# A change to a kernel

A Trainium2 kernel in Tile for eight cores. Each change is traced through the code before it is run; then its result is given, and at the end why.

## The inputs

From the reference program:

~~~python
D_MODEL = 1024
BATCH = 1
SEQ = 2048
DEPTH = 2
GRID_W = 64
CTX_LEN = 256
EPS = 1e-6
GDN_QK_HEADS = 8
GDN_V_HEADS = 16
GDN_HEAD_DIM = 128
GDN_QK_W = GDN_QK_HEADS * GDN_HEAD_DIM
GDN_V_W = GDN_V_HEADS * GDN_HEAD_DIM
GDN_QKV_W = 2 * GDN_QK_W + GDN_V_W
GDN_IN_W = GDN_QKV_W + GDN_V_W + 4 * GDN_V_HEADS
GDN_CHUNK = 64
LRU_W = D_MODEL
LRU_BLOCKS = 4
LRU_BS = LRU_W // LRU_BLOCKS
RG_C = 8.0
CONV_W = 4
CONV_LEFT = 2
N_GDN = (DEPTH + 1) // 2
N_LRU = DEPTH // 2
kernel_name = "hybrid_gdn_rglru_prefix_dit"
~~~

The reference program's inputs, by name, type and shape, before any split over the cores:

~~~text
x: bfloat16 [1, 2048, 1024]
c: bfloat16 [1, 1024]
ctx: bfloat16 [1, 256, 1024]
c_ctx: bfloat16 [1024]
mod_w: bfloat16 [2, 1024, 3072]
mod_b: bfloat16 [2, 3072]
norm_g: bfloat16 [2, 1024]
gdn_w_in: bfloat16 [1, 1024, 6208]
gdn_conv: bfloat16 [1, 4, 4096]
gdn_a_log: bfloat16 [1, 2, 16]
gdn_dt_bias: bfloat16 [1, 2, 16]
gdn_norm_g: bfloat16 [1, 128]
gdn_w_out: bfloat16 [1, 2048, 1024]
lru_w_in: bfloat16 [1, 1024, 2048]
lru_conv_w: bfloat16 [1, 4, 1024]
lru_conv_b: bfloat16 [1, 1024]
lru_w_r: bfloat16 [1, 2, 4, 256, 256]
lru_b_r: bfloat16 [1, 2, 1024]
lru_w_i: bfloat16 [1, 2, 4, 256, 256]
lru_b_i: bfloat16 [1, 2, 1024]
lru_lambda: bfloat16 [1, 2, 1024]
lru_w_out: bfloat16 [1, 1024, 1024]
final_g: bfloat16 [1024]
~~~

## The kernel

This version passes the check below. Parts that the changes do not touch are left out, as marked.

~~~python
# ... lines 1 to 6 stand in the diff
ACT = mybir.ActivationFunctionType
OP = mybir.AluOpType
ALL = ("core_a", "core_b", "hbm")
RG = [list(range(8))]
EPS = 1e-6
# ... lines 12 to 17 stand in the diff
def _bwd_chunk(n):
    return 1 - n if n < 2 else 19 - n
def _rev(t, a, b):
    return t[:, b : (a - 1 if a else None) : -1]
def kernel(tc, ins, outs):
    nc = tc.nc
# ... lines 24 to 26 left out
    pid = nc.sync.partition_id()
# ... lines 28 to 53 left out
    from contextlib import ExitStack
    es = ExitStack()
    cp = es.enter_context(tc.tile_pool(name="const", bufs=1))
    psA = es.enter_context(tc.tile_pool(name="psA", bufs=5, space=PS))
    psS = es.enter_context(tc.tile_pool(name="psS", bufs=3, space=PS))
    def PA(dt=F, n=512):
        return psA.tile([128, n], dt, name="pa", tag="pa")
    def PG():
        return psA.tile([128, 4, 128], F, name="pg", tag="pa")
    def PSq():
        return psS.tile([128, 4, 128], F, name="pq", tag="pq")
# ... lines 65 to 95 left out
    def rows(src):
        return src.rearrange("a (b p) -> (a b) p", p=128)
    nc.scalar.dma_start(out=P0[0:8, :], in_=rows(ins["c"][:]))
    nc.scalar.dma_start(out=P0[8:16, :], in_=ins["c_ctx"][:].rearrange("(b p) -> b p", p=128))
    nc.scalar.dma_start(out=P0[16:22, :], in_=rows(ins["mod_b"][:]))
    nc.scalar.dma_start(out=P0[22:38, :], in_=rows(ins["norm_g"][:]))
# ... lines 102 to 104 left out
    pt0 = PA(BF, 1024)
    nc.tensor.transpose(pt0[:, 0:128], P0[:], IDN)
    nc.vector.tensor_copy(Pc[:], pt0[:, 0:128])
    kk_p = es.enter_context(tc.tile_pool(name="kk", bufs=1))
    o_acc = kk_p.tile([128, NCH, 2, 128], BF, name="o_acc", tag="kA")
    zs = kk_p.tile([128, 2, NCH * 128], BF, name="zs", tag="kB")
    qT = kk_p.tile([128, NCH, 128], BF, name="qT", tag="kC")
    xT = kk_p.tile([128, 8, OWN], BF, name="xT")
    g4 = kk_p.tile([128, NCH, 4], F, name="g4")
    lw = es.enter_context(tc.tile_pool(name="lw", bufs=1))
    es1 = ExitStack()
    gp = es1.enter_context(tc.tile_pool(name="gdn", bufs=1))
    kvt = gp.tile([128, NCH, 3, 128], BF, name="kvt")
    ktok = kvt[:, :, 0, :]
# ... lines 119 to 122 left out
    kqs = gp.tile([128, NCH, 128], BF, name="kqs")
    rk2 = gp.tile([128, NCH], F, name="rk2")
    qbd = []
    for i in range(NQB):
        t = gp.tile([128, 16, 2, 128], BF, name=f"qbd{i}")
        nc.gpsimd.memset(t[:], 0.0)
        qbd.append(t)
    Sst = [gp.tile([128, 4, 128], BF, name=f"S{i}") for i in range(2)]
# ... lines 131 to 134 left out
    neg_eg = gp.tile([128, NCH, 4], F, name="neg_eg")
    kds = gp.tile([128, NCH, 4], F, name="kds")
    glx = gp.tile([128, NCH, 4], F, name="glx")
    es2 = ExitStack()
    wp = es2.enter_context(tc.tile_pool(name="win", bufs=1, side="right"))
    Wg = lw.tile([128, 8, 768], BF, name="Wg", tag="Wg")
# ... lines 141 to 143 left out
    win = ins["gdn_w_in"][0].rearrange("(k p) c -> p k c", p=128)
    hT = lw.tile([128, 8, NCH * 128], BF, name="hT", tag="big")
    diag0 = wp.tile([128, 4, 4, 128], BF, name="diag0")
    es3 = ExitStack()
    xp = es3.enter_context(tc.tile_pool(name="xp", bufs=3))
    xl = ins["x"][0].rearrange("(n p) d -> p n d", p=128)
    xts = {}
    def load_x(c0, nb):
        xt = xp.tile([128, 4, 1024], BF, name="xt", tag="xt")
        src = ins["ctx"][0].rearrange("(n p) d -> p n d", p=128) if c0 == 0 else xl[:, c0 - 2 : c0 - 2 + nb]
        nc.sync.dma_start(out=xt[:, 0:nb], in_=src)
        xts[c0] = xt
    modws = []
    for l in range(2):
        modw = xp.tile([128, 8, 384], BF, name=f"modw{l}", bufs=1)
        nc.sync.dma_start(out=modw[:], in_=ins["mod_w"][l].rearrange("(k p) c -> p k c", p=128))
        modws.append(modw)
# ... lines 161 to 163 left out
    nc.scalar.activation(sct[:], Pc[:, 0:16], ACT.Tanh, scale=0.5)
# ... lines 165 to 168 left out
    pmod = PA()
    first = True
    for l in range(2):
        for t in range(3):
            o0 = t * 4 + l * 2
            for k in range(8):
                nc.tensor.matmul(pmod[:, o0 : o0 + 2], lhsT=modws[l][:, k, t * 128 : t * 128 + 128], rhs=scb[:, k, :], start=first, stop=(k == 7), skip_group_check=True)
                first = False
    mymod = cp.tile([128, 3, 2, 2], F, name="mymod")
    mb = Pc[:, 16:22].rearrange("p (l t) -> p t l", l=2).unsqueeze(3).broadcast_to([128, 3, 2, 2])
# ... lines 179 to 181 left out
    with tc.collective(replica_groups=RG, shared_outs=[modall[:]], sems=1) as cc:
        (recv,) = cc.sems
        inc = cc.remote_dma_broadcast_einops(modall[:], mymod_f, remote_sem=recv, repeat="R p f -> S p R f")
        cc.wait_inc(recv, inc, acquire=[modall[:]])
    with tc.issue_after(mmi.ins):
        nc.vector.memset(Wg[:, :, 0:1], 0.0)
    nc.sync.dma_start(out=Wg[:, :, 0:128], in_=win[:, :, bass.ds(pid * 128, 128)])
    nc.sync.dma_start(out=Wg[:, :, 128:256], in_=win[:, :, bass.ds(1024 + pid * 128, 128)])
    nc.sync.dma_start(out=Wg[:, :, 256:512], in_=win[:, :, bass.ds(2048 + pid * 256, 256)])
    gc_d = ins["gdn_conv"][0]
    gcv = gc_d[:, 0:2048].rearrange("j (s c) -> s j c", s=2)
    for sg in range(2):
        nc.sync.dma_start(out=P2[4 * sg : 4 * sg + 4, :], in_=gcv[sg][:, bass.ds(pid * 128, 128)])
    nc.sync.dma_start(out=P2[8:12, :], in_=gc_d[:, bass.ds(2048 + pid * 256, 128)])
    nc.sync.dma_start(out=P2[12:16, :], in_=gc_d[:, bass.ds(2176 + pid * 256, 128)])
# ... lines 197 to 199 left out
    nc.sync.dma_start(out=P2[16:17, :], in_=ins["gdn_norm_g"][:])
    nc.sync.dma_start(out=P1[32:64, :], in_=rows(ins["lru_conv_w"][0]))
    nc.sync.dma_start(out=P1[64:72, :], in_=rows(ins["lru_conv_b"][:]))
    nc.sync.dma_start(out=P1[72:88, :], in_=rows(ins["lru_b_r"][0]))
# ... lines 204 to 222 left out
    def GATE(l, v, m):
        return MOD[:, 16 + m, 2 * l + v : 2 * l + v + 1]
# ... lines 225 to 231 left out
    rp = es2.enter_context(tc.tile_pool(name="raw", bufs=2, side="right"))
    def hblk(blk):
# ... lines 234 to 245 left out
        sl = slice(c0, c0 + nb)
# ... lines 247 to 251 left out
        for k in range(8):
# ... lines 253 to 257 left out
            dst = hT[:, k, c0 * 128 : (c0 + nb) * 128]
# ... lines 259 to 263 left out
    def inproj(chunks, early=False):
# ... lines 265 to 279 left out
        for m in range(4):
            ps = PI()
            for k in range(8):
                nc.tensor.matmul(ps[:, 0 : hi - lo], lhsT=Wg[:, k, m * 128 : m * 128 + 128], rhs=hT[:, k, lo:hi], start=(k == 0), stop=(k == 7))
            nc.any.tensor_copy(raw[:, m, a0 : a0 + hi - lo], ps[:, 0 : hi - lo])
# ... lines 285 to 287 left out
        for m in (1, 2, 3, 0):
            ps = PI()
            for j in range(4):
                nc.tensor.matmul(ps[:, 0:n], lhsT=diag0[:, m, j, :], rhs=raw[:, m, j : j + n], start=(j == 0), stop=(j == 3))
            th = rp.tile([128, 384], BF, name="th")
            tanh_i.append(nc.scalar.activation(th[:, 0:n], ps[:, 0:n], ACT.Tanh, scale=0.5))
            if m == 0:
                dst = qT[:, c0 : c0 + nb, :].rearrange("p c t -> p (c t)")
            elif m == 1:
                dst = kT[:, 0:nb, :].rearrange("p c t -> p (c t)")
            else:
                dst = vT[:, m - 2, 0:n]
            nc.vector.scalar_tensor_tensor(dst, th[:, 0:n], 1.0, ps[:, 0:n], OP.add, OP.mult)
            yield
        for i, c in enumerate(chunks):
# ... lines 303 to 310 left out
            nc.vector.reciprocal(rk2[:, c : c + 1], sk[:])
            nc.gpsimd.tensor_tensor(irk[:, c : c + 1], sk[:], powh[:, 0:1], OP.pow)
            nc.vector.tensor_copy(kvt[:, c].rearrange("p a d -> p (a d)"), pt[:, 0:384])
            nc.gpsimd.tensor_tensor(vtok[:, c], vtok[:, c], irk[:, c : c + 1].unsqueeze(2).broadcast_to([128, 2, 128]), OP.mult)
# ... lines 315 to 317 left out
            nc.vector.scalar_tensor_tensor(kkf[:, c, :], pk[:, 0, :], rk2[:, c : c + 1], NDIAG, OP.mult, OP.mult)
            nc.scalar.activation(kqs[:, c, :], pk[:, 1, :], ACT.Copy, scale=rk2[:, c : c + 1])
# ... lines 320 to 323 left out
    def zproj(chunks):
        c0, n = chunks[0], len(chunks) * 128
        t0 = c0 * 128
        for m in range(2):
            ps = PA()
            for k in range(8):
                nc.tensor.matmul(ps[:, 0:n], lhsT=Wg[:, k, 512 + m * 128 : 640 + m * 128], rhs=hT[:, k, t0 : t0 + n], start=(k == 0), stop=(k == 7))
            th = rp.tile([128, 384], BF, name="th")
            tanhs.append(nc.scalar.activation(th[:, 0:n], ps[:, 0:n], ACT.Tanh, scale=0.5))
            nc.vector.scalar_tensor_tensor(zs[:, m, t0 : t0 + n], th[:, 0:n], 1.0, ps[:, 0:n], OP.add, OP.mult)
# ... lines 334 to 344 left out
    def both(a, b):
        la = lb = True
        while la or lb:
# ... lines 348 to 350 left out
    def dpart(g):
        while not d_free(g):
            yield
        n0, G = GN[g]
        D = dp.tile([128, 4, 4, 128], BF, name="D", bufs=3)
        Ds[g] = D
        for i in range(G):
# ... lines 358 to 361 left out
            nc.tensor.matmul(pd[:], lhsT=nsT3[0:108, u, :], rhs=E3[0:108, jn : jn + 4].unsqueeze(2).broadcast_to([108, 4, 128]), start=False, stop=False, skip_group_check=True)
            for s in range(4):
                nc.tensor.matmul(pd[:, s, :], lhsT=E3[0:108, jn + s : jn + s + 1].broadcast_to([108, 128]), rhs=gcT3[0:108, u, :], start=False, stop=True, skip_group_check=True)
            nc.scalar.activation(D[:, i], pd[:], ACT.Exp)
            yield
    def vpart(g):
        n0, G = GN[g]
        D = Ds[g]
        vdf = dp.tile([128, 4, G, 32], BF, name="vdf", tag="vdf")
        vdb = dp.tile([128, 2, G, 32], BF, name="vdb", tag="vdb")
        b0, b1 = sorted((_bwd_chunk(n0), _bwd_chunk(n0 + G - 1)))
        for i in range(4):
            q = slice(32 * i, 32 * i + 32)
            kf = kkf[q, n0 : n0 + G, q].unsqueeze(2).broadcast_to([32, G, 2, 32])
            kb = _rev(kkf[q], b0, b1)[:, :, q].unsqueeze(2).broadcast_to([32, G, 2, 32])
            nc.vector.tensor_tensor(vdf[q, 0:2].rearrange("p s g c -> p g s c"), D[q, 0:G, 0:2, q], kf, OP.mult)
            nc.vector.tensor_tensor(vdb[q].rearrange("p s g c -> p g s c"), D[q, 0:G, 2:4, q], kb, OP.mult)
# ... lines 379 to 392 left out
    def back(g, eng):
# ... lines 394 to 398 left out
        for j in range(14, 0, -1):
            w = 15 - j
            eng.tensor_tensor(tmp[0:NB, 0:j, 0:w], xin[0:NB, 0:j, j : j + 1].broadcast_to([NB, j, w]), X[0:NB, j : j + 1, j + 1 : 16].broadcast_to([NB, j, w]), OP.mult)
# ... lines 402 to 414 left out
    def group_a(g, eng):
        yield from dpart(g)
        yield from vpart(g)
        yield from back(g, eng)
    def idle(k):
        for _ in range(k):
            yield
    def until(f):
        while not f():
            yield
    v_done = set()
    def mark(g):
        v_done.add(g)
        yield
    def back2(g):
        yield from back(g, nc.gpsimd)
# ... lines 431 to 436 left out
    def pair(t, n):
        a, b = n, _bwd_chunk(n)
        st = b - a
        e = b + (1 if st > 0 else -1)
        return t[:, a : (e if e >= 0 else None) : st]
    def step(g, n):
        n0, G = GN[g]
        i = n - n0
        D = Ds[g]
        cf, cb_ = n, _bwd_chunk(n)
# ... lines 447 to 449 left out
        Q16 = qb[:, i : 4 * G : G, 0, :]
        T16 = qb[:, i : 4 * G : G, 1, :]
        def d4(t):
            return t.rearrange("p (d h) c -> p d h c", d=2)
        def b4(t):
# ... lines 455 to 472 stand in the diff
            nc.tensor.matmul(pz2[:], lhsT=IDN, rhs=T16, start=True, stop=False, skip_group_check=True)
        for s in range(4):
            nc.tensor.matmul(pz2[:, s, :], lhsT=Q16[:, s, :], rhs=zt[:, s], start=(s == 0 and n < 6), stop=True, skip_group_check=True)
        QT = sq.tile([128, 4, 128], BF, name="QT")
        if n >= 6:
            nc.scalar.copy(QT[:], pz2[:])
        else:
            nc.vector.tensor_tensor(QT[:], pz2[:], T16, OP.add)
        pz3 = PG()
        for s in range(4):
# ... lines 483 to 492 stand in the diff
        py = PG()
        for s in range(4):
            nc.tensor.matmul(py[:, s, :], lhsT=Vo[:, s], rhs=QT[:, s, :], start=(s == 0), stop=True, skip_group_check=True)
        yt = sq.tile([128, 4, 128], BF, name="yt")
        nc.scalar.copy(yt[:], py[:])
# ... lines 498 to 503 stand in the diff
            if pe_add:
                nc.tensor.matmul(pq[:], lhsT=IDN, rhs=Qd[:], start=True, stop=False, skip_group_check=True)
            for s in range(4):
                nc.tensor.matmul(pq[:, s, :], lhsT=yt[:, s], rhs=cur[s], start=(s == 0 and not pe_add), stop=True, skip_group_check=True)
            if pe_add:
                nc.scalar.copy(Qn[:], pq[:])
# ... lines 510 to 514 left out
        for s in range(4):
            nc.tensor.matmul(pw[:, s, :], lhsT=Ke[:, s], rhs=cur[s], start=(s == 0), stop=True, skip_group_check=True)
        wT = sq.tile([128, 4, 128], BF, name="wT")
        nc.scalar.copy(wT[:], pw[:])
        qd = sq.tile([128, 4, 128], BF, name="qd")
        nc.vector.tensor_tensor(d4(qd[:]), d4(ebc[:]), b4(qT), OP.mult)
        yield
        S0, S1 = Sst[n % 2], Sst[(n + 1) % 2]
        pv = PSq()
# ... lines 524 to 527 left out
        ysb = sq.tile([128, 4, 128], BF, name="ysb")
        nc.scalar.copy(ysb[:], pv[:])
        yield
        pS = PSq()
        for s in range(4):
            nc.tensor.matmul(pS[:, s, :], lhsT=Kd[:, s], rhs=ysb[:, s], start=(s == 0), stop=True, skip_group_check=True)
        for s in range(4):
            nc.vector.scalar_tensor_tensor(S1[:, s], S0[:, s], glx[:, n, s : s + 1], pS[:, s, :], OP.mult, OP.add)
        po = PSq()
        for s in range(4):
            nc.tensor.matmul(po[:, s, :], lhsT=S0[:, s], rhs=qd[:, s], start=(s == 0), stop=False, skip_group_check=True)
        for s in range(4):
            nc.tensor.matmul(po[:, s, :], lhsT=ysb[:, s], rhs=Pt[:, s], start=False, stop=True, skip_group_check=True)
        yield
        second = (n == 1) or (n >= 10)
        if second:
            nc.vector.tensor_tensor(pair(o_acc, n), d4(po[:]), pair(o_acc, n), OP.add)
        else:
            nc.scalar.copy(pair(o_acc, n), d4(po[:]))
        yield
    zall = ([0, 1], [2, 3, 4], [5, 6, 7], [8, 9, 10], [11, 12, 13], [14, 15], [16, 17])
    def onorm(ca, cb2):
        sel = slice(ca, cb2 + 1, cb2 - ca)
        oq = fp.tile([128, 2, 2, 128], BF, name="oq")
        nc.vector.tensor_tensor(oq[:], o_acc[:, sel], o_acc[:, sel], OP.mult)
        q2 = fp.tile([128, 2, 128], BF, name="q2")
        nc.scalar.activation(q2[:], qT[:, sel, :], ACT.Square, scale=0.256)
        yield
        pn = PG()
        nc.tensor.matmul(pn[:], lhsT=ones_b[:], rhs=oq[:].rearrange("p a h t -> p (a h) t"), start=True, stop=False, skip_group_check=True)
        for c in range(2):
            nc.tensor.matmul(pn[:, 2 * c : 2 * c + 2], lhsT=ones_b[:], rhs=q2[:, c : c + 1, :].broadcast_to([128, 2, 128]), start=False, stop=True, skip_group_check=True)
        rs = fp.tile([128, 2, 2, 128], F, name="rs")
        rsf = rs[:].rearrange("p a h t -> p (a h) t")
        with tc.issue_after(pre6.ins):
            nc.scalar.activation(rsf, pn[:], ACT.Ln, bias=eps_on[:], scale=1.0 / 128)
        rsb = fp.tile([128, 2, 2, 128], BF, name="rsb")
        nc.scalar.activation(rsb[:], rs[:], ACT.Exp, scale=-0.5)
        yield
        fo = rsb
        nc.vector.tensor_tensor(fo[:], o_acc[:, sel], rsb[:], OP.mult)
        yield
        for a, c in enumerate((ca, cb2)):
# ... lines 571 to 581 stand in the diff
        for _ in g:
            pass
    def mix(a, b, ra=1, rb=1):
        live = [True, True]
        while any(live):
            for q, (g, r_) in enumerate(((a, ra), (b, rb))):
                for _ in range(r_):
                    if live[q] and next(g, "end") == "end":
                        live[q] = False
    def chain(*gs):
        for g in gs:
            yield from g
    pab = PA()
# ... lines 595 to 600 left out
    run(hblk([0, 1]))
    run(hblk([2, 3, 4, 5]))
# ... lines 603 to 609 left out
    run(hblk([14, 15, 16, 17]))
# ... lines 611 to 618 left out
    with tc.issue_after(tanh_i[-1].ins):
        preg = nc.scalar.preload_act_table_set("natural_log_exp_and_others")
    gt = es3.enter_context(tc.tile_pool(name="gates", bufs=1))
# ... lines 622 to 626 left out
    with tc.issue_after(preg.ins):
# ... lines 628 to 632 left out
    def f8(t):
        return t[:].rearrange("p a b c -> p (a b c)").unsqueeze(1).broadcast_to([128, NCH, 8])
# ... lines 635 to 640 left out
    with tc.issue_after(preg.ins):
# ... lines 642 to 645 left out
    with tc.issue_after(preg.ins):
        nc.scalar.activation(lamn[:], lamn[:], ACT.Exp)
    lz = gt.tile([128, NCH, 8], F, name="lz")
    nc.scalar.activation(lz[:], ez[:], ACT.Ln, bias=onec[:])
    sp4 = cp.tile([128, 16], F, name="sp4")
    nc.scalar.activation(sp4[:], lamn[:], ACT.Ln, bias=onec[:])
# ... lines 652 to 660 left out
    for kd, dst in ((0, g4), (1, lbs)):
        src = lz[:].rearrange("p c (d k h) -> p c d k h", d=2, k=2)
        nc.vector.tensor_copy(dst[:, :, 0:2], src[:, :, 0, kd, :])
        nc.vector.tensor_copy(dst[:, 0:2, 2:4], src[:, 1::-1, 1, kd, :])
        nc.vector.tensor_copy(dst[:, 2:18, 2:4], src[:, 17:1:-1, 1, kd, :])
    pcs = PA()
# ... lines 667 to 680 left out
    nc.scalar.activation(kds[:].rearrange("p n s -> p (n s)"), kdt[:], ACT.Exp)
    nc.scalar.activation(glx[:].rearrange("p n s -> p (n s)"), gtot[:], ACT.Exp)
    nc.vector.tensor_scalar(neg_eg[:].rearrange("p n s -> p (n s)"), egt[:], -1.0, None, OP.mult)
    def split_T(srcf, parts, dstT):
        st = gt.tile([128, 2, parts, 36], BF, name="spl", tag="spl", bufs=2)
        cur = srcf
        for i in range(parts):
            s3 = cur.rearrange("p (u c) -> p u c", u=2)
            nc.vector.tensor_copy(st[:, :, i, :], s3)
            if i + 1 < parts:
                nx = gt.tile([128, NCH * 4], F, name="nx", tag="nx", bufs=2)
# ... lines 692 to 694 left out
        for u in range(2):
            pt = PA(BF, 1024)
# ... lines 697 to 702 left out
    pte = PA(BF, 1024)
# ... lines 704 to 708 left out
    dp = es1.enter_context(tc.tile_pool(name="dp", bufs=2, reuse_waits="tile"))
    sq = es1.enter_context(tc.tile_pool(name="seq", bufs=2, reuse_waits="tile"))
    mix(group_a(0, nc.gpsimd), inproj([16, 17], True), 1, 2)
    run(inproj([4, 5], True))
    run(inproj([14, 15], True))
    run(dpart(1))
    run(vpart(1))
    with tc.issue_after(xin_dma[1].ins):
        group_b(0)
    mix(inproj([6, 7], True), chain(idle(4), back(1, nc.gpsimd)))
# ... lines 719 to 721 left out
    def tail():
        yield from inproj([8, 9])
        yield from inproj([10, 11])
        ip_done.append(1)
        fillers.append(chain(vpart(2), dpart(3), vpart(3), idle(2), back2(2), back2(3), until(lambda: 4 in v_done), back2(4)))
        fillers.append(chain(idle(8), dpart(4), vpart(4), idle(6), mark(4)))
        for blk in zall:
# ... lines 729 to 736 stand in the diff
            pt = PA(BF, 1024)
            sl = slice(m * 128, m * 128 + 128)
            nc.tensor.transpose(pt[:, 0:128], xo_t[:, 0, sl], IDN)
            nc.tensor.transpose(pt[:, 128:256], xo_t[:, 1, sl], IDN)
            nc.tensor.transpose(pt[:, 256:294], xo_t[0:38, 2, sl], IDN[0:38, 0:38])
            nc.any.tensor_copy(xT[:, m, 2:258], pt[:, 0:256])
            nc.any.tensor_copy(xT[:, m, 0:2], pt[:, 256:258])
            nc.any.tensor_copy(xT[:, m, 258:294], pt[:, 258:294])
            yield
    def wload():
        for _ in range(6):
            yield
        wo0_d = ins["gdn_w_out"][0].rearrange("(k p) c -> p k c", p=128)
        for k in range(4):
            nc.gpsimd.dma_start(out=Wo0[:, 4 * k : 4 * k + 4], in_=wo0_d[:, 4 * k : 4 * k + 4])
            yield
        xcr = ins["x"][0].rearrange("(r c) d -> c r d", c=64)
        for c in range(8):
            nc.sync.dma_start(out=xo_t[32 * (c % 4) : 32 * (c % 4) + 32, c // 4, :], in_=xcr[bass.ds(pid * 8 + c, 1), :, :].rearrange("a r d -> (a r) d"))
            if c % 2 == 1:
                yield
        nc.sync.dma_start(out=xo_t[0:2, 2, :], in_=xcr[bass.ds((pid * 8 + 63) % 64, 1), 30:32, :].rearrange("a r d -> (a r) d"))
        nc.sync.dma_start(out=xo_t[2:3, 2, :], in_=xcr[bass.ds((pid * 8 + 8) % 64, 1), 0:1, :].rearrange("a r d -> (a r) d"))
        cx = ins["ctx"][0]
        nc.sync.dma_start(out=xo_t[3:5, 2, :], in_=cx[bass.ds((pid * 32 + 254) % 256, 2), :])
        nc.sync.dma_start(out=xo_t[5:37, 2, :], in_=cx[bass.ds(pid * 32, 32), :])
        nc.sync.dma_start(out=xo_t[37:38, 2, :], in_=cx[bass.ds((pid * 32 + 32) % 256, 1), :])
# ... lines 764 to 769 stand in the diff
    nstep = 0
    z = tail()
    zdone = False
    norms = []
# ... lines 774 to 781 stand in the diff
            n = L[0]
# ... lines 783 to 792 stand in the diff
            if L[2] == 3 and n in (5, 9):
                b_want.append(grp[n] + 2)
        while b_want and b_want[0] in a_fin:
            b_done.add(b_want[0])
            group_b(b_want.pop(0))
        for _ in range(0 if zdone else (4 if not ip_done else tick % 2)):
            if next(z, "end") == "end":
                zdone = True
                es2.close()
                Wo0 = lw.tile([128, 16, 1024], BF, name="Wo0", tag="big")
# ... lines 803 to 814 stand in the diff
                fillers.append(chain(onorm(0, 1), ctx_halo()))
                fillers.append(wload())
                break
        for q in (fillers, norms):
# ... lines 819 to 846 stand in the diff
                    nc.gpsimd.dma_start(out=Wri[:, 1, d], in_=ins["lru_w_i"][0][d].rearrange("n (k p) c -> p n k c", p=128))
        nc.gpsimd.dma_start(out=Wo1[:], in_=ins["lru_w_out"][0].rearrange("(k p) c -> p k c", p=128))
        nc.gpsimd.dma_start(out=gbc[:], in_=ins["final_g"][:].unsqueeze(0).broadcast_to([128, 1024]))
    diag1 = lw2.tile([128, 8, 4, 128], BF, name="diag1")
    for m in range(8):
        for j in range(4):
# ... lines 853 to 866 stand in the diff
    for m in range(8):
        nc.tensor.matmul(pnf[:, 0:OWN], lhsT=ones_b[:], rhs=x1q[:, m], start=(m == 0), stop=(m == 7))
    rs1 = hp.tile([128, OWN], F, name="rs1")
    nc.scalar.activation(rs1[:], pnf[:, 0:OWN], ACT.Ln, bias=epst[:], scale=1.0 / 1024)
    nc.scalar.activation(rs1[:], rs1[:], ACT.Exp, scale=-0.5)
    h1 = hp.tile([128, 8, OWN], BF, name="h1")
    for m in range(8):
        nc.vector.tensor_tensor(h1[:, m], x1T[:, m], rs1[:], OP.mult)
        nc.scalar.activation(h1[:, m, 0:HALO], h1[:, m, 0:HALO], ACT.Identity, bias=SHIFT(1, 0, m), scale=SCALE(1, 0, m))
        nc.vector.tensor_scalar(h1[:, m, HALO:OWN], h1[:, m, HALO:OWN], SCALE(1, 1, m), SHIFT(1, 1, m), OP.mult, OP.add)
    xb = hp.tile([128, 8, OWN], BF, name="xb")
    xc = kk_p.tile([128, 8, 288], BF, name="xc", tag="kC")
    hbr = cp.tile([128, 32], F, name="hbr")
    nc.vector.tensor_scalar(hbr[:], Pm[:, 72:104], 0.5, None, OP.mult)
    gp2 = es.enter_context(tc.tile_pool(name="gp2", bufs=2, reuse_waits="tile"))
    avbv = lw.tile([128, 2, 2, 8, 288], F, name="avbv", tag="big")
    av = avbv[:, 0]
    bv = avbv[:, 1]
    tl = bv
    thi = kk_p.tile([128, 2, 8, 288], BF, name="thi", tag="kB")
    rsum = cp.tile([128, 2, 2, 8], F, name="rsum")
    def xpart(nblk):
        mp = slice(2 * nblk, 2 * nblk + 2)
# ... lines 890 to 896 stand in the diff
        for sl in (slice(258, 259), slice(OWN - 1, OWN)):
            nc.vector.tensor_scalar(xb[:, mp, sl], xb[:, mp, sl], owt[:, 1:2], None, OP.mult)
        for m in (2 * nblk, 2 * nblk + 1):
            ps = PSq().rearrange("p a b -> p (a b)")
            for j in range(4):
                nc.tensor.matmul(ps[:, 0:256], lhsT=diag1[:, m, j, :], rhs=xb[:, m, j : j + 256], start=(j == 0), stop=False, skip_group_check=True)
                nc.tensor.matmul(ps[:, 256:288], lhsT=diag1[:, m, j, :], rhs=xb[:, m, HALO + j : HALO + j + 32], start=False, stop=(j == 3), skip_group_check=True)
            nc.vector.tensor_scalar(xc[:, m], ps[:, 0:288], Pm[:, 64 + m : 65 + m], None, OP.add)
    lasts = []
    def gpart(nblk):
        for m in (2 * nblk, 2 * nblk + 1):
            mo = m % 2
            for d in range(2):
                e = d * 8 + m
                for gate in range(2):
                    ps = PA()
                    for k in range(2):
                        nc.tensor.matmul(ps[:, 0:288], lhsT=Wri[:, gate, d, nblk, k, mo * 128 : mo * 128 + 128], rhs=xc[:, 2 * nblk + k], start=(k == 0), stop=(k == 1))
                    bb = hbr[:, gate * 16 + e : gate * 16 + e + 1]
                    if gate == 0:
                        thr = gp2.tile([128, 288], F, name="thr", bufs=3)
                        nc.scalar.activation(thr[:], ps[:, 0:288], ACT.Tanh, bias=bb, scale=0.5, accum_out=rsum[:, d, 1, m : m + 1])
                        nc.vector.tensor_reduce(rsum[:, d, 0, m : m + 1], thr[:, 256:288], mybir.AxisListType.X, OP.add)
                        nc.scalar.activation(av[:, d, m], thr[:], ACT.Exp, bias=nsp4[:, e : e + 1], scale=nsp4[:, e : e + 1])
                        lasts.append(nc.scalar.activation(tl[:, d, m], thr[:], ACT.Tanh, bias=sp4[:, e : e + 1], scale=sp4[:, e : e + 1]))
                    else:
                        lasts.append(nc.scalar.activation(thi[:, d, m], ps[:, 0:288], ACT.Tanh, bias=bb, scale=0.5))
                a2 = gp2.tile([128, 288], F, name="a2")
# ... lines 925 to 947 stand in the diff
    summ = hp.tile([128, 2, 2, 8, 2], F, name="summ")
    for seg in range(2):
# ... lines 950 to 976 stand in the diff
        Aq = gp2.tile([128, 8, 2, 8], F, name="Aq")
        Hq = gp2.tile([128, 8, 2, 8], F, name="Hq")
        for s in range(2):
            rs_ = slice(None) if d == 0 else slice(None, None, -1)
            nc.vector.tensor_copy(Aq[:, :, s, :], sv[:, d, 0, :, s, rs_])
# ... lines 982 to 984 left out
        nc.vector.tensor_tensor_scan(st[:].rearrange("p m s -> p (m s)"), Aq[:].rearrange("p m s R -> p (m s R)"), Hq[:].rearrange("p m s R -> p (m s R)"), 0.0, OP.mult, OP.add)
        oh = owt[:, 2 + 16 * d : 18 + 16 * d].unsqueeze(1).broadcast_to([128, 8, 16])
        nc.vector.tensor_tensor(st[:], st[:], oh, OP.mult)
        nc.vector.tensor_reduce(hin[:, d, :], st[:], mybir.AxisListType.X, OP.add)
    for d in range(2):
        e = 0 if d == 0 else 255
# ... lines 991 to 1008 stand in the diff
        for m in range(8):
            o0 = (m % 2) * 256 + t * 128
            nc.vector.scalar_tensor_tensor(x2b[:, m], pos[m // 2][:, o0 : o0 + 128], GATE(1, 0, m), x1T[:, m, 2 + t * 128 : 130 + t * 128], OP.mult, OP.add)
            if m % 4 == 3:
                nc.scalar.activation(x2q[:, m - 3 : m + 1], x2b[:, m - 3 : m + 1], ACT.Square)
        pn = PSq()
        for m in range(8):
            nc.tensor.matmul(pn[:, 0, 0:1], lhsT=x2q[:, m], rhs=ones_b[:, 0:1], start=(m == 0), stop=(m == 7))
        rs2 = hp.tile([128, 1], F, name=f"rs2{t}")
        nc.vector.tensor_scalar(rs2[:], pn[:, 0, 0:1], 1.0 / 1024, EPS, OP.mult, OP.add)
        nc.gpsimd.tensor_tensor(rs2[:], rs2[:], powc[:, 0:1], OP.pow)
        pt = psS.tile([128, 1024], BF, name="ptf", tag="pq")
        for m in range(8):
# ... lines 1022 to 1032 stand in the diff
~~~

## The check

Each version is built for the chip and then run in the instruction-level simulator with its race detector on. The run must end, and the outputs must be finite and agree with the reference within bounds. A version can fail by a data race, a semaphore race, a deadlock, NaN or inf, wrong values, a read of memory that it has not written, or a refusal by the build. The simulator fills memory that was never written with NaN and refuses most reads of bytes that still belong to an earlier tile. Tile gives a tile its slot at its first write; tiles of one tag take their slots in the order in which the code first writes them, while other ready work may be reordered; a deadlock over slots is found when the kernel is built. The race detector takes semaphore waits and drains, with what follows from them, as order. Queue order serves between TensorE's matmuls and transposes, except in the row-tile case below; on another engine it does not order a compute instruction's write after an earlier compute instruction's read, whatever the distance. It also counts as data races, when nothing orders them, two engines on one PSUM bank and 32-partition quadrant, reads included; two matmuls from different row tiles of one tiling mode into one bank and quadrant; and two Pool instructions in which different Q7 cores both read or both write the same 16 partitions, the cores being counted from each operand's start partition. A wait on an engine's compute instruction covers its earlier compute instructions. Most reads of SBUF or PSUM bytes last written under another tensor's name are refused, padding included.

## Change 1, to the kernel above

~~~diff
--- before.py
+++ after.py
@@ -1,6 +1,7 @@
 import numpy as np
 import ml_dtypes
 import concourse.bass as bass
+from concourse.replica_groups import get_cc_xor_peer_info
 from concourse import mybir
 BF = mybir.dt.bfloat16
 F = mybir.dt.float32
@@ -12,6 +13,9 @@
 NCH = 18
 HALO = 259
 OWN = 294
+N1 = 192
+N2 = OWN - N1
+H2 = 67
 def input_shard_spec():
     return {"mod_w": (None, None, ALL), "mod_b": (None, ALL)}
 NQB = 2
@@ -455,18 +459,14 @@
             return pair(t, n).unsqueeze(2).broadcast_to([128, 2, 2, 128])
         Ot = sq.tile([128, 4, 128], BF, name="Ot")
         Vo = sq.tile([128, 4, 128], BF, name="Vo")
-        Pt = sq.tile([128, 4, 128], BF, name="Pt", bufs=3)
         nc.vector.tensor_tensor(d4(Ot[:]), d4(D[:, i]), b4(kk16), OP.mult)
         nc.vector.tensor_tensor(d4(Vo[:]), d4(D[:, i]), b4(kko), OP.mult)
-        (nc.gpsimd if n >= 10 else nc.vector).tensor_tensor(d4(Pt[:]), d4(D[:, i]), b4(kqs), OP.mult)
         yield
         pz = PG()
         for s in range(4):
             nc.tensor.matmul(pz[:, s, :], lhsT=Ot[:, s], rhs=T16[:, s, :], start=(s == 0), stop=True, skip_group_check=True)
         zt = sq.tile([128, 4, 128], BF, name="zt")
         nc.scalar.copy(zt[:], pz[:])
-        Ke = sq.tile([128, 4, 128], BF, name="Ke")
-        nc.gpsimd.tensor_tensor(d4(Ke[:]), b4(ktok), neg_eg[:, n].rearrange("p (d h) -> p d h", d=2).unsqueeze(3).broadcast_to([128, 2, 2, 128]), OP.mult)
         yield
         pz2 = PG()
         if n >= 6:
@@ -483,10 +483,6 @@
             nc.tensor.matmul(pz3[:, s, :], lhsT=zt[:, s], rhs=Q16[:, s, :], start=(s == 0), stop=True, skip_group_check=True)
         Qd = sq.tile([128, 4, 128], BF, name="Qd")
         nc.vector.tensor_tensor(Qd[:], pz3[:], Q16, OP.add)
-        kds2 = sq.tile([128, 4], F, name="kds2")
-        nc.vector.tensor_tensor(kds2[:].rearrange("p (d h) -> p d h", d=2), kds[:, n].rearrange("p (d h) -> p d h", d=2), pair(rk2, n).unsqueeze(2).broadcast_to([128, 2, 2]), OP.mult)
-        Kd = sq.tile([128, 4, 128], BF, name="Kd", bufs=3)
-        nc.gpsimd.tensor_tensor(d4(Kd[:]), b4(ktok), kds2[:].rearrange("p (d h) -> p d h", d=2).unsqueeze(3).broadcast_to([128, 2, 2, 128]), OP.mult)
         yield
         ebc = sq.tile([128, 4, 128], BF, name="ebc")
         nc.sync.dma_start(out=ebc[:].rearrange("p s t -> p (s t)"), in_=eg_d[n : n + 1].rearrange("n s t -> n (s t)").broadcast_to([128, 512]))
@@ -498,6 +494,17 @@
         yield
         cur = [Qd[:, s, :] for s in range(4)]
         for it in range(3):
+            if it == 0:
+                Ke = sq.tile([128, 4, 128], BF, name="Ke")
+                nc.gpsimd.tensor_tensor(d4(Ke[:]), b4(ktok), neg_eg[:, n].rearrange("p (d h) -> p d h", d=2).unsqueeze(3).broadcast_to([128, 2, 2, 128]), OP.mult)
+            elif it == 1:
+                kds2 = sq.tile([128, 4], F, name="kds2")
+                nc.vector.tensor_tensor(kds2[:].rearrange("p (d h) -> p d h", d=2), kds[:, n].rearrange("p (d h) -> p d h", d=2), pair(rk2, n).unsqueeze(2).broadcast_to([128, 2, 2]), OP.mult)
+                Kd = sq.tile([128, 4, 128], BF, name="Kd")
+                nc.gpsimd.tensor_tensor(d4(Kd[:]), b4(ktok), kds2[:].rearrange("p (d h) -> p d h", d=2).unsqueeze(3).broadcast_to([128, 2, 2, 128]), OP.mult)
+            else:
+                Pt = sq.tile([128, 4, 128], BF, name="Pt")
+                (nc.gpsimd if n >= 10 else nc.vector).tensor_tensor(d4(Pt[:]), d4(D[:, i]), b4(kqs), OP.mult)
             pq = PG()
             Qn = sq.tile([128, 4, 128], BF, name="Qn", tag="Qn", bufs=4)
             pe_add = it < (0 if n < 6 else 1 if n < 10 else 2)
@@ -571,11 +578,15 @@
             for h in range(2):
                 zc = zs[:, h, c * 128 : c * 128 + 128]
                 if c < 2:
-                    dst = sendb[:, 4 * c : 4 * c + 4, h, HALO + 2 : HALO + 34]
+                    dst = sendb2[:, 4 * c : 4 * c + 4, h, H2 + 2 : H2 + 34]
                     nc.gpsimd.tensor_tensor(dst, fo[:, a, h].rearrange("p (S t) -> p S t", S=4), zc.rearrange("p (S t) -> p S t", S=4), OP.mult)
                 else:
                     r0 = 2 * (c - 2)
-                    dst = sendb[:, :, h, 2:258].rearrange("p S (c r) -> p S c r", r=32)[:, :, :, r0 : r0 + 2]
+                    if 4 <= r0 < 28:
+                        dst = sendb1[:, :, h].rearrange("p S (c r) -> p S c r", r=24)[:, :, :, r0 - 4 : r0 - 2]
+                    else:
+                        r8 = r0 if r0 < 4 else r0 - 24
+                        dst = sendb2[:, :, h, 2:66].rearrange("p S (c r) -> p S c r", r=8)[:, :, :, r8 : r8 + 2]
                     eng = nc.gpsimd if (h == 0 and a == 0) else nc.vector
                     eng.tensor_tensor(dst, fo[:, a, h].rearrange("p (r S c) -> p S c r", r=2, S=8), zc.rearrange("p (r S c) -> p S c r", r=2, S=8), OP.mult)
     def run(g):
@@ -729,8 +740,8 @@
             yield from zproj(blk)
     def ctx_halo():
         for h in range(2):
-            nc.vector.tensor_copy(sendb[:, 1:8, h, HALO : HALO + 2], sendb[:, 0:7, h, HALO + 32 : HALO + 34])
-            nc.gpsimd.tensor_copy(sendb[:, 0:7, h, HALO + 34 : HALO + 35], sendb[:, 1:8, h, HALO + 2 : HALO + 3])
+            nc.vector.tensor_copy(sendb2[:, 1:8, h, H2 : H2 + 2], sendb2[:, 0:7, h, H2 + 32 : H2 + 34])
+            nc.gpsimd.tensor_copy(sendb2[:, 0:7, h, H2 + 34 : H2 + 35], sendb2[:, 1:8, h, H2 + 2 : H2 + 3])
         yield
     def xtrans():
         for m in range(8):
@@ -764,6 +775,23 @@
         for _ in range(6):
             yield
         yield from xtrans()
+    def exchange(src, n, o0):
+        dst = rcv[:, o0 : o0 + 16 * n].rearrange("p (S f) -> p S f", S=8)
+        with tc.collective(replica_groups=RG, shared_outs=[dst], sems=1) as cc:
+            (recv,) = cc.sems
+            inc = cc.remote_dma_broadcast_einops(dst, src[:].rearrange("p S h t -> p S (h t)"), remote_sem=recv, rearrange="R p S f -> S p R f")
+            cc.wait_inc(recv, inc, acquire=[dst])
+    def oproj(m, n, o0):
+        ps = PA()
+        for k in range(16):
+            nc.tensor.matmul(ps[:, 0:n], lhsT=Wo0[:, k, m * 128 : m * 128 + 128], rhs=rcv[:, o0 + k * n : o0 + k * n + n], start=(k == 0), stop=(k == 15))
+        return ps
+    def oproj1():
+        for m in range(8):
+            ps = oproj(m, N1, 0)
+            xv = xT[:, m, 2:258].rearrange("p (c r) -> p c r", r=32)[:, :, 4:28]
+            nc.vector.scalar_tensor_tensor(xv, ps[:, 0:N1].rearrange("p (c r) -> p c r", r=24), GATE(0, 0, m), xv, OP.mult, OP.add)
+            yield
     grp = {n: g for g, (n0, G) in enumerate(GN) for n in range(n0, n0 + G)}
     live = []
     tick = 0
@@ -774,8 +802,9 @@
     b_want = []
     b_done = {0, 1}
     fillers = []
-    while nstep < 18 or live or norms or fillers:
-        if nstep < 18 and tick % 4 == 0 and grp[nstep] in b_done:
+    rcv = None
+    while nstep < 18 or live or norms or len(fillers) > 1:
+        if nstep < 18 and tick % 3 == 0 and grp[nstep] in b_done:
             live.append([nstep, step(grp[nstep], nstep), 0])
             nstep += 1
         for L in list(live):
@@ -783,10 +812,10 @@
             if next(L[1], "end") == "end":
                 live.remove(L)
                 if n >= 10:
-                    norms.append(onorm(_bwd_chunk(n), n))
+                    norms.append(chain(onorm(_bwd_chunk(n), n), mark(100 + n)))
                 continue
             L[2] += 1
-            if L[2] == 1:
+            if L[2] == 7:
                 s0_done.add(n)
             if L[2] == 3 and n == 1:
                 b_want.append(2)
@@ -803,12 +832,13 @@
                 es4 = ExitStack()
                 op = es4.enter_context(tc.tile_pool(name="own", bufs=1, reuse_waits="tile"))
                 xo_t = lw.tile([128, 3, 1024], BF, name="xo_t", tag="Wg")
-                sendb = op.tile([128, 8, 2, OWN], BF, name="sendb")
+                sendb1 = op.tile([128, 8, 2, N1], BF, name="sendb1")
+                sendb2 = op.tile([128, 8, 2, N2], BF, name="sendb2")
                 for h in range(2):
-                    nc.gpsimd.memset(sendb[:, 0:1, h, 0:2], 0.0)
-                    nc.gpsimd.memset(sendb[:, 7:8, h, 258:259], 0.0)
-                    nc.gpsimd.memset(sendb[:, 0:1, h, HALO : HALO + 2], 0.0)
-                    nc.gpsimd.memset(sendb[:, 7:8, h, HALO + 34 : HALO + 35], 0.0)
+                    nc.gpsimd.memset(sendb2[:, 0:1, h, 0:2], 0.0)
+                    nc.gpsimd.memset(sendb2[:, 7:8, h, 66:67], 0.0)
+                    nc.gpsimd.memset(sendb2[:, 0:1, h, H2 : H2 + 2], 0.0)
+                    nc.gpsimd.memset(sendb2[:, 7:8, h, H2 + 34 : H2 + 35], 0.0)
                 fp = es4.enter_context(tc.tile_pool(name="fin", bufs=2, reuse_waits="tile"))
                 with tc.issue_after(tanhs[-1].ins):
                     pre6 = nc.scalar.preload_act_table_set("natural_log_exp_and_others")
@@ -819,28 +849,30 @@
             for g in list(q[:3]):
                 if next(g, "end") == "end":
                     q.remove(g)
+        if 115 in v_done:
+            v_done.remove(115)
+            rcv = lw.tile([128, 16 * OWN], BF, name="rcv", tag="Wg")
+            exchange(sendb1, N1, 0)
+            fillers.append(chain(idle(5), oproj1()))
         tick += 1
     for h in range(2):
-        lasth = nc.vector.tensor_copy(sendb[:, 1:8, h, 0:2], sendb[:, 0:7, h, 256:258])
-        nc.scalar.copy(sendb[:, 0:7, h, 258:259], sendb[:, 1:8, h, 2:3])
-    rcv = lw.tile([128, 8, 2 * OWN], BF, name="rcv", tag="Wg")
-    sb3 = sendb[:].rearrange("p S h t -> p S (h t)")
-    with tc.collective(replica_groups=RG, shared_outs=[rcv[:]], sems=1) as cc:
-        (recv,) = cc.sems
-        inc = cc.remote_dma_broadcast_einops(rcv[:], sb3, remote_sem=recv, rearrange="R p S f -> S p R f")
-        trig = [q for q in nc.cur_bb.bb.instructions if "Remote" in type(q).__name__ or "Remote" in str(getattr(q, "opcode", ""))][-1]
-        cc.wait_inc(recv, inc, acquire=[rcv[:]])
+        nc.vector.tensor_copy(sendb2[:, 1:8, h, 0:2], sendb2[:, 0:7, h, 64:66])
+        nc.scalar.copy(sendb2[:, 0:7, h, 66:67], sendb2[:, 1:8, h, 2:3])
+    exchange(sendb2, N2, 16 * N1)
+    trig = [q for q in nc.cur_bb.bb.instructions if "Remote" in type(q).__name__ or "Remote" in str(getattr(q, "opcode", ""))][-1]
+    while fillers:
+        run(fillers.pop(0))
     es4.close()
     es1.close()
     lw2 = es.enter_context(tc.tile_pool(name="lw2", bufs=1, reuse_waits="tile"))
-    Wi1 = lw2.tile([128, 8, 2048], BF, name="Wi1", tag="Wi1")
+    Wi1 = [lw2.tile([128, 8, 1024], BF, name=f"Wi1_{i}", tag=f"Wi1_{i}") for i in range(2)]
     wi1_d = ins["lru_w_in"][0].rearrange("(k p) c -> p k c", p=128)
     Wri = lw2.tile([128, 2, 2, 4, 2, 256], BF, name="Wri")
     Wo1 = lw2.tile([128, 8, 1024], BF, name="Wo1")
     gbc = lw2.tile([128, 1024], BF, name="gbc")
     with tc.issue_after(trig):
         for h in range(2):
-            nc.gpsimd.dma_start(out=Wi1[:, :, 1024 * h : 1024 * h + 1024], in_=wi1_d[:, :, 1024 * h : 1024 * h + 1024])
+            nc.gpsimd.dma_start(out=Wi1[h][:], in_=wi1_d[:, :, 1024 * h : 1024 * h + 1024])
             if h == 0:
                 for d in range(2):
                     nc.gpsimd.dma_start(out=Wri[:, 0, d], in_=ins["lru_w_r"][0][d].rearrange("n (k p) c -> p n k c", p=128))
@@ -853,14 +885,15 @@
             nc.vector.tensor_scalar(diag1[:, m, j, :], IDN, Pm[:, 32 + j * 8 + m : 33 + j * 8 + m], None, OP.mult)
     hp = es.enter_context(tc.tile_pool(name="hp", bufs=1, reuse_waits="tile"))
     f1 = es.enter_context(tc.tile_pool(name="f1", bufs=2, reuse_waits="tile"))
-    x1T = kk_p.tile([128, 8, OWN], F, name="x1T", tag="kA")
+    x1T = xT
     x1q = hp.tile([128, 8, OWN], BF, name="x1q", tag="u4")
     for m in range(8):
-        ps = PA()
-        for k in range(16):
-            nc.tensor.matmul(ps[:, 0:OWN], lhsT=Wo0[:, k, m * 128 : m * 128 + 128], rhs=rcv[:, k // 2, (k % 2) * OWN : (k % 2) * OWN + OWN], start=(k == 0), stop=(k == 15))
-        nc.vector.scalar_tensor_tensor(x1T[:, m, 0:HALO], ps[:, 0:HALO], GATE(0, 0, m), xT[:, m, 0:HALO], OP.mult, OP.add)
-        nc.vector.scalar_tensor_tensor(x1T[:, m, HALO:OWN], ps[:, HALO:OWN], GATE(0, 1, m), xT[:, m, HALO:OWN], OP.mult, OP.add)
+        ps = oproj(m, N2, 16 * N1)
+        for dst, a, b, w in ((xT[:, m, 0:6], 0, 6, 0), (xT[:, m, 30:254].rearrange("p (c r) -> p c r", r=32)[:, :, 0:8], 6, 62, 0), (xT[:, m, 254:259], 62, 67, 0), (xT[:, m, HALO:OWN], 67, 102, 1)):
+            src = ps[:, a:b]
+            if b - a == 56:
+                src = src.rearrange("p (c r) -> p c r", r=8)
+            nc.vector.scalar_tensor_tensor(dst, src, GATE(0, w, m), dst, OP.mult, OP.add)
         nc.scalar.activation(x1q[:, m], x1T[:, m], ACT.Square)
     pn = PG()
     pnf = pn[:].rearrange("p a b -> p (a b)")
@@ -890,7 +923,7 @@
         for m in (2 * nblk, 2 * nblk + 1):
             ps = PA()
             for k in range(8):
-                nc.tensor.matmul(ps[:, 0:OWN], lhsT=Wi1[:, k, m * 128 : m * 128 + 128], rhs=h1[:, k], start=(k == 0), stop=(k == 7))
+                nc.tensor.matmul(ps[:, 0:OWN], lhsT=Wi1[0][:, k, m * 128 : m * 128 + 128], rhs=h1[:, k], start=(k == 0), stop=(k == 7))
             nc.vector.tensor_copy(xb[:, m], ps[:, 0:OWN])
         for sl in (slice(0, 2), slice(HALO, HALO + 2)):
             nc.vector.tensor_scalar(xb[:, mp, sl], xb[:, mp, sl], owt[:, 0:1], None, OP.mult)
@@ -925,23 +958,12 @@
                 nc.gpsimd.tensor_tensor(a2[:], av[:, d, m], av[:, d, m], OP.mult)
                 nc.vector.scalar_tensor_tensor(tl[:, d, m], a2[:], 1.0, tl[:, d, m], OP.add, OP.mult)
                 nc.vector.scalar_tensor_tensor(thi[:, d, m], thi[:, d, m], 1.0, xc[:, m], OP.add, OP.mult)
-    gz = hp.tile([128, 8, 256], BF, name="gz", tag="u3")
-    def zpart(m):
-        ps = PSq().rearrange("p a b -> p (a b)")
-        for k in range(8):
-            nc.tensor.matmul(ps[:, 0:256], lhsT=Wi1[:, k, 1024 + m * 128 : 1152 + m * 128], rhs=h1[:, k, 2:258], start=(k == 0), stop=(k == 7))
-        th = f1.tile([128, 256], F, name="th1")
-        lasts.append(nc.scalar.activation(th[:], ps[:, 0:256], ACT.Tanh, scale=0.5))
-        nc.vector.tensor_scalar(th[:], th[:], 0.25, 0.25, OP.mult, OP.add)
-        nc.vector.tensor_tensor(gz[:, m], th[:], ps[:, 0:256], OP.mult)
     xpart(0)
     xpart(1)
     for nblk in range(4):
         gpart(nblk)
         if nblk + 2 < 4:
             xpart(nblk + 2)
-        zpart(2 * nblk)
-        zpart(2 * nblk + 1)
     nc.vector.tensor_tensor(rsum[:, :, 1], rsum[:, :, 1], rsum[:, :, 0], OP.subtract)
     nc.vector.tensor_scalar(rsum[:, :, 1], rsum[:, :, 1], 256.0, None, OP.add)
     nc.vector.tensor_scalar(rsum[:, :, 0], rsum[:, :, 0], 32.0, None, OP.add)
@@ -950,27 +972,40 @@
         nc.vector.tensor_tensor(rsum[:, :, seg], rsum[:, :, seg], nsp4[:].rearrange("p (d m) -> p d m", d=2), OP.mult)
     with tc.issue_after(lasts[-1].ins):
         lastx = nc.scalar.activation(summ[:, :, :, :, 0], rsum[:], ACT.Exp)
-    hv = lw2.tile([128, 2, 8, 288], F, name="hv", tag="Wi1")
+    hv = [kk_p.tile([128, 8, 288], F, name="hv0", tag="kA"), lw2.tile([128, 8, 288], F, name="hv1", tag="Wi1_0")]
     for q in range(4):
         mq = slice(2 * q, 2 * q + 2)
         with tc.issue_after(lastx.ins):
-            nc.scalar.activation(bv[:, :, mq], bv[:, :, mq], ACT.Sqrt)
+            lastq = nc.scalar.activation(bv[:, :, mq], bv[:, :, mq], ACT.Sqrt)
         for m in range(2 * q, 2 * q + 2):
             for d in range(2):
                 (nc.vector if d == 0 else nc.gpsimd).tensor_tensor(bv[:, d, m], thi[:, d, m], bv[:, d, m], OP.mult)
                 for seg, (s0, s1) in enumerate(((256, 288), (0, 256))):
                     sl = slice(s0, s1) if d == 0 else slice(s1 - 1, (s0 - 1) if s0 else None, -1)
-                    nc.vector.tensor_tensor_scan(hv[:, d, m, sl], av[:, d, m, sl], bv[:, d, m, sl], 0.0, OP.mult, OP.add)
+                    nc.vector.tensor_tensor_scan(hv[d][:, m, sl], av[:, d, m, sl], bv[:, d, m, sl], 0.0, OP.mult, OP.add)
+    gz = hp.tile([128, 8, 256], BF, name="gz", tag="u3")
+    yv = hp.tile([128, 8, 256], BF, name="yv")
+    for m in range(8):
+        ps = PSq().rearrange("p a b -> p (a b)")
+        for k in range(8):
+            nc.tensor.matmul(ps[:, 0:256], lhsT=Wi1[1][:, k, m * 128 : m * 128 + 128], rhs=h1[:, k, 2:258], start=(k == 0), stop=(k == 7))
+        th = f1.tile([128, 256], F, name="th1")
+        with tc.issue_after(lastq.ins):
+            nc.scalar.activation(th[:], ps[:, 0:256], ACT.Tanh, scale=0.5)
+        nc.scalar.activation(yv[:, m], th[:], ACT.Copy, bias=0.25, scale=0.25)
+        nc.scalar.copy(gz[:, m], ps[:, 0:256])
     for d in range(2):
         for seg, (s0, s1) in enumerate(((256, 288), (0, 256))):
             e = s1 - 1 if d == 0 else s0
-            nc.vector.tensor_copy(summ[:, d, seg, :, 1], hv[:, d, :, e])
+            nc.vector.tensor_copy(summ[:, d, seg, :, 1], hv[d][:, :, e])
     sall = hp.tile([128, 8, 64], F, name="sall")
     sf = summ[:].rearrange("p d s m a -> p (d s m a)")
     with tc.collective(replica_groups=RG, shared_outs=[sall[:]], sems=1) as cc:
         (recv,) = cc.sems
         inc = cc.remote_dma_broadcast_einops(sall[:], sf, remote_sem=recv, repeat="R p f -> S p R f")
         cc.wait_inc(recv, inc, acquire=[sall[:]])
+    for m in range(8):
+        nc.gpsimd.tensor_tensor(gz[:, m], gz[:, m], yv[:, m], OP.mult)
     sv = sall[:].rearrange("p R (d s m a) -> p d a m s R", d=2, s=2, m=8)
     hin = hp.tile([128, 2, 8], F, name="hin")
     for d in range(2):
@@ -991,18 +1026,18 @@
         t1 = gp2.tile([128, 8], F, name="t1")
         nc.vector.tensor_tensor(t1[:], av[:, d, :, e], hin[:, d, :], OP.mult)
         nc.vector.tensor_tensor(bv[:, d, :, e], bv[:, d, :, e], t1[:], OP.add)
-    yv = hp.tile([128, 8, 256], BF, name="yv")
     for m in range(8):
-        nc.vector.tensor_tensor_scan(hv[:, 0, m, 0:256], av[:, 0, m, 0:256], bv[:, 0, m, 0:256], 0.0, OP.mult, OP.add)
-        nc.vector.tensor_tensor_scan(hv[:, 1, m, 255::-1], av[:, 1, m, 255::-1], bv[:, 1, m, 255::-1], 0.0, OP.mult, OP.add)
-        nc.gpsimd.tensor_tensor(hv[:, 0, m, 0:256], hv[:, 0, m, 0:256], hv[:, 1, m, 0:256], OP.add)
-        nc.gpsimd.tensor_tensor(yv[:, m], hv[:, 0, m, 0:256], gz[:, m], OP.mult)
+        nc.vector.tensor_tensor_scan(hv[0][:, m, 0:256], av[:, 0, m, 0:256], bv[:, 0, m, 0:256], 0.0, OP.mult, OP.add)
+        nc.vector.tensor_tensor_scan(hv[1][:, m, 255::-1], av[:, 1, m, 255::-1], bv[:, 1, m, 255::-1], 0.0, OP.mult, OP.add)
+        nc.gpsimd.tensor_tensor(hv[0][:, m, 0:256], hv[0][:, m, 0:256], hv[1][:, m, 0:256], OP.add)
+        nc.gpsimd.tensor_tensor(yv[:, m], hv[0][:, m, 0:256], gz[:, m], OP.mult)
     ov = out_dram.rearrange("(r R t c) d -> t c r R d", R=8, t=2, c=4)
     fallb = lw.tile([128, 2, 8, 1024], BF, name="fallb", tag="big")
     pos = [PA() for _ in range(4)]
     for k in range(8):
         for m in range(8):
             nc.tensor.matmul(pos[m // 2][:, (m % 2) * 256 : (m % 2) * 256 + 256], lhsT=Wo1[:, k, m * 128 : m * 128 + 128], rhs=yv[:, k], start=(k == 0 and m % 2 == 0), stop=(k == 7), skip_group_check=True)
+    fins = []
     for t in range(2):
         x2b = hp.tile([128, 8, 128], BF, name=f"x2b{t}")
         x2q = hp.tile([128, 8, 128], BF, name=f"x2q{t}")
@@ -1022,11 +1057,22 @@
             nc.tensor.transpose(pt[:, m * 128 : m * 128 + 128], x2b[:, m], IDN)
         fin = hp.tile([128, 1024], BF, name=f"fin{t}")
         nc.vector.scalar_tensor_tensor(fin[:], pt[:], rs2[:], gbc[:], OP.mult, OP.mult)
-        fall = fallb[:, t]
-        with tc.collective(replica_groups=RG, shared_outs=[fall], sems=1) as cc:
-            (recv,) = cc.sems
-            inc = cc.remote_dma_broadcast_einops(fall, fin[:], remote_sem=recv, repeat="R p f -> S p R f")
-            cc.wait_inc(recv, inc, acquire=[fall])
-        for c in range(4):
-            (nc.sync if c % 2 == 0 else nc.scalar).dma_start(out=ov[t, c], in_=fall[32 * c : 32 * c + 32])
+        fins.append(fin)
+    with tc.collective(replica_groups=RG, shared_outs=[fallb[:]], sems=2) as cc:
+        for arm in tc.SwitchCoreId([mybir.EngineType.Pool]):
+            rank = arm.logical % 8
+            peer = [get_cc_xor_peer_info(arm.logical - rank + r_, r_, node_id_4=arm.node_id_4) for r_ in range(8)]
+            if not rank:
+                cc.wait_entry_barrier(synchronizes=[fallb[:, :, 1:8]])
+            for t in range(2):
+                if rank:
+                    cc.remote_dma(fallb[:, t, rank, :], fins[t][:], remote_sem=cc.sems[t], pid=peer[rank].peer_pid, routing_id=peer[rank].peer_routing_id, dma_engine_mask=peer[rank].peer_dma_mask)
+                else:
+                    cc.wait_inc(cc.sems[t], sum(bin(p.peer_dma_mask).count("1") for p in peer[1:]), acquire=[fallb[:, t, 1:8]])
+    for t in range(2):
+        nc.vector.tensor_copy(fallb[:, t, 0, :], fins[t][:])
+    with tc.If(pid == 0):
+        for t in range(2):
+            for c in range(4):
+                nc.sync.dma_start(out=ov[t, c], in_=fallb[32 * c : 32 * c + 32, t])
     es.close()
~~~

### Trace

1. The hunks in order.
- Imports and constants: N1 = 192, N2 = 102, H2 = 67.
- `step`: Ke, Kd, kds2 and Pt move into the `it` loop. Pt and Kd lose `bufs=3` and take the pool's 2.
- `onorm`, `ctx_halo`: sendb splits into sendb1 (192 columns) and sendb2 (102).
- New `exchange`, `oproj`, `oproj1`. The step interval goes from 4 ticks to 3, `s0_done` moves to `L[2] == 7`, and `mark(100 + n)` is added.
- After norm 15: rcv (tag "Wg") and the first exchange. The second follows the loop, then the left fillers.
- Wi1 becomes two tiles. x1T becomes xT (bf16), updated in place.
- `zpart` moves behind Sqrt. hv splits over tags "kA" and "Wi1_0". gz and yv are built on ScalarE and multiplied on Pool.
- The last gather sends to rank 0 only, with two semaphores, and stores under `tc.If(pid == 0)`.

2. Do the shorter-lived Ke, Kd and Pt fit two slots? The visible yields of `step` put Ot/Vo at advance 1, zt at 2, Qd at 3 and yt at 4. If the omitted lines 510 to 514 hold one yield per iteration, Ke is written at 5, Kd at 6 and Pt at 7, with pw at 8, pv at 9, and pS and po at 10. Steps start at least 3 ticks apart. Kd of step 0 is written at tick 6 and read at 10, and step 2 writes its own at 12. Pt: 7, read at 10, next user of the slot at 13. Ke: 5, read at 8, next at 11. The middle trip n = 9 has the same offsets. Each slot's last read is written in the code before its next first write, so no slot cycle forms.

3. Do older tiles survive the 3-tick interval? yt is written at 4 and read until 7; two steps later it is 10. Vo is written at 1, read at 4, and reused at 7. qd is written at 8, read at 10, and reused at 14. Qn has 4 slots and 3 uses per step; step 0's last is last read at tick 9, and the next user of its slot is step 2's first, at 11. The state Sst: step n writes S1 at 3n + 10, and step n + 1 reads it at 3n + 12. The order in the code holds.

4. D is now read as late as Pt. Could `dpart` be traced onto a D slot still wanted? `s0_done.add(n)` moved from advance 1 to 7, which is just the advance that writes Pt under the yield count above. `d_free` itself is left out. The qbd slots are protected by `L[2] == 3`, where Qd has already read Q16; that is unchanged.

5. The column maps of the send buffers. sendb1 takes r0 = 4..26 into columns c*24 + r0 - 4, so 8*24 = 192. sendb2: r0 = 0, 2 go to r8 = 0, 2, and r0 = 28, 30 go to 4, 6; column 2 + 8c + r8 ends at 65. The left halo reads 64:66, which is c = 7, r = 30, 31, as the old 256:258 was. Column 66 holds the right halo, and H2 + 35 = 102. The memsets cover exactly the halo ends of ranks 0 and 7. Every column has a writer.

6. Is sendb1 complete when 115 is marked? Rows 4..27 are chunks 4..15. The pairs are (9,10), (8,11), (7,12), (6,13), (5,14), (4,15). Norms advance first-in-first-out, three at a time and with equal length, so those of n = 10..14 end no later than 15's. Only chunks 2, 3, 16, 17 and the context ones remain, and they write sendb2. The mark is consumed in the tick that sets it, and the loop cannot end before, since `norms` still holds the generator.

7. Layout of rcv. `exchange` fills [R, (h t)] from o0, so k = 2R + h begins at o0 + k*n, as `oproj` reads. The second part starts at 3072 and ends at 3072 + 1632 = 4704 = 16*294. Back in xT: columns 0:6 from 0:6. The seven groups 30 + 32j..37 + 32j hold r = 28..31 of c = j and r = 0..3 of the next, from 6:62. Columns 254:259 come from 62:67 and 259:294 from 67:102. `oproj1` covers r = 4..27. All 294 columns are updated once.

8. rcv shares the one "Wg" slot with xo_t. Is xo_t finished first? wload needs 6 yields, 4 weight loads, 4 row yields and 8 transposes, about 22 ticks. z advances every second tick after `ip_done`; with about 14 zproj yields it ends near tick 27, and wload, at first fourth in `fillers`, of which three advance per tick, near 60. Step 15 starts no earlier than 45, lasts about 12 advances and is followed by a norm of several yields, so 115 falls past 60; group gating delays it further. `idle(5)` adds room for `oproj1`, which reads Wo0 and xT. The exact counts lie in omitted lines, but xo_t's first write clearly comes before rcv's. This closes as probable.

9. Could norms run before fp and sendb exist? Step 10 starts at tick 30 or later and ends near 42, while zdone is near 27. The margin is smaller than before but present.

10. The loop exits with one filler possibly left, which is then run after the second exchange and before `es1.close()`. `oproj1` uses rcv, Wo0 and xT, none in es1 or es4. The second exchange writes other columns of rcv.

11. hv0 needs 8*288*4 = 9216 bytes, equal to o_acc's 18*2*128*2 = 9216 in "kA"; o_acc was last read in onorm. hv1 takes the "Wi1_0" slot (16384 bytes) after xpart(3), its last reader. Both are fully written by the scans over 0:256 and 256:288 before `summ` reads.

12. The late z part. `lastq` is the fourth Sqrt; Tanh on ScalarE follows it. `ACT.Copy` with bias 0.25 and scale 0.25 yields 0.25*th + 0.25, and gz holds the PSUM copy. The Trainium skill says ScalarE may read PSUM and that scale and bias may be immediates. The Pool product has gz and yv in SBUF only, so the PSUM ban on Pool is not touched. yv is rewritten later after gz took its value. The arithmetic matches the old gz up to bf16 rounding.

13. bf16 xT as the residual: x arrived as bf16, one rounding per sum is added, and the output is bf16 too. The error is of the same size as the output rounding.

14. The last gather. For r_ = 1..7, peer r_ has core base + r_ and exclusive-or r_, which names base, rank 0. A sender uses `peer[rank]` and slot `rank`; rank 0 waits on sems[t] for the bit counts of all seven masks. The semaphores are per t, so the two transfers cannot fill each other's count, the trap the Trainium skill's DMA page names for a shared semaphore. Slot 0 is copied locally on VectorE, outside the remote range 1:8.

15. May a sender write into rank 0's fallb while avbv still holds that slot? Only rank 0 calls `wait_entry_barrier`, which fits a builder whose `remote_dma` waits for readiness by itself, rank 0 having no send. The code printed does not show this; it is the riskiest point for a race.

16. Only rank 0 stores: `with tc.If(pid == 0)` around sync DMAs, with pid a sync value. The view fallb[32c:32c+32, t] is [32, 8, 1024], matching ov[t, c]. Whether the other cores' outputs are compared is not printed; if they were, they would stay unwritten.

17. Weighing: index maps, slots and lifetimes all close. What stays open is the readiness of rank 0's buffer and stores by one core only, both visibly deliberate but resting on unseen conventions, then the tick margin of step 8. No certain fault was met. The riskiest new access is the remote write to `fallb[:, t, rank, :]`, closed by the collective's `shared_outs=[fallb[:]]` and entry barrier. The forecast is a pass.

Verdict before the run: it passes the check (chance of passing: 68 in 100).

### Result

The version passed the check.

## Why change 1 passed

A near version read memory that it had not written, or went out of bounds:

~~~text
concourse.bass_interp.WorkerFailure: Worker process crashed during simulation: 2 (exit code 1)
Worker 2 raised RuntimeError: Attempt to read data for sbuf tensor fallb_5761 (id: 673) accessed memory that's potentially conflicting with
- avbv_5081 (line 915, id: 615)
~~~

From that version to this one:

~~~diff
--- before.py
+++ after.py
@@ -1072,5 +1072,7 @@
     for t in range(2):
         nc.vector.tensor_copy(fallb[:, t, 0, :], fins[t][:])
-        for c in range(4):
-            (nc.sync if c % 2 == 0 else nc.scalar).dma_start(out=ov[t, c], in_=fallb[32 * c : 32 * c + 32, t])
+    with tc.If(pid == 0):
+        for t in range(2):
+            for c in range(4):
+                nc.sync.dma_start(out=ov[t, c], in_=fallb[32 * c : 32 * c + 32, t])
     es.close()
~~~

The easiest break is the final gather. `fallb` takes the "big" slot that `avbv` held. After the change the seven cores other than rank 0 receive nothing into `fallb[:, t, 1:8]`: a sender runs only `cc.remote_dma(...)` toward rank 0, and their own `nc.vector.tensor_copy(fallb[:, t, 0, :], fins[t][:])` fills slot 0 alone. On those cores slots 1 to 7 still hold bytes last written under the name `avbv`.

The store `in_=fallb[32 * c : 32 * c + 32, t]` reads all eight slots. In the near version every core ran it, and worker 2 was refused: a read of `fallb_5761` that conflicts with `avbv_5081`. That is the check's stated rule on bytes last written under another tensor's name.

`with tc.If(pid == 0):` confines the read to the one core whose slots are all written: slots 1 to 7 by the senders, slot 0 by the copy. There `cc.wait_inc(cc.sems[t], ..., acquire=[fallb[:, t, 1:8]])` makes the later read wait. The call itself executes nothing in the arm; it binds later accesses of the acquired buffer, here the store after the join.

The passing kernel before the change needed no condition, because `remote_dma_broadcast_einops(fall, fin[:], ..., repeat="R p f -> S p R f")` filled all eight slots on every core.

The trace in hindsight. The forecast was right. Steps 14 and 16 hold the deciding facts, but neither joins them: step 16 saw only "unwritten" outputs as the danger of one-core stores, not that the other seven cores have no data in slots 1 to 7 to read. The last step closed the remote write, not that local read. Step 8 is false in "about 22 ticks": `wload` idles for six yields twice, the second time just before `yield from xtrans()`, so it yields 6 + 4 + 4 + 6 + 8 = 28 times. Step 4 is conditional: Pt is at advance 7 only if lines 510 to 514 yield once per iteration, which is unprinted. Steps 2, 3, 8 and 9 also rest on omitted yields, step 15 on unseen builder behaviour. The pass settles the doubts over readiness, store coverage and slot order for the simulator only; on a chip, not run.

To carry over. When a gather sent to every core becomes one sent to a single core, check that every later read of those slots of the receive buffer that a core does not write itself is confined to the core that receives, since elsewhere these slots can still hold the earlier tile's bytes.
